# A change to a kernel

A Trainium2 kernel in Tile. Each change is traced through the code before it is run; then its result is given, and at the end why.

## The inputs

From the reference program:

~~~python
D_MODEL = 1024
BATCH = 1
SEQ = 256
DEPTH = 2
N_MIXERS = 2
N_RET_LAYERS = (DEPTH + 1) // 2
N_MLA_LAYERS = DEPTH // 2
MIX_WIDTH = D_MODEL
MEM_LEN = 256
MEM_HEADS = 4
MEM_HEAD_DIM = 64
MEM_WIDTH = MEM_HEADS * MEM_HEAD_DIM
TOK_WIDTH = MIX_WIDTH - MEM_WIDTH
RET_HEADS = 6
RET_DK = 128
RET_DV = TOK_WIDTH // RET_HEADS
RET_CHUNK = 128
RET_IN = 4 * TOK_WIDTH + MEM_WIDTH
MLA_HEADS = 6
MLA_NOPE = 64
MLA_ROPE = 32
MLA_DV = TOK_WIDTH // MLA_HEADS
MLA_Q_RANK = 256
MLA_KV_RANK = 128
MLA_IN = MLA_Q_RANK + MLA_KV_RANK + MLA_ROPE + MEM_WIDTH
MLA_SCALE = (MLA_NOPE + MLA_ROPE) ** -0.5
Q_BLOCK = 128
D_FF = 2816
FFN_RES_WEIGHT = 0.5
ROPE_THETA = 10000.0
NORM_EPS = 1e-6
kernel_name = "hybrid_retention_mla_memory_macaron_encoder"
_drawn_inputs = setup_inputs
def setup_inputs(seed: int = 0) -> dict:
    key = jax.random.key(seed)
    ks = jax.random.split(key, 17)
    f32 = jnp.float32
    def w(k, shape, fan_in):
        return jax.random.normal(k, shape, f32) * (fan_in ** -0.5)
    def gain(k, shape):
        return 1.0 + 0.02 * jax.random.normal(k, shape, f32)
    x = jax.random.normal(ks[0], (BATCH, SEQ, D_MODEL), f32)
    mem = jax.random.normal(ks[1], (BATCH, MEM_LEN, D_MODEL), f32)
    offsets = jax.random.randint(ks[2], (BATCH, 1), 0, 1024, dtype=jnp.int32)
    positions = (offsets + jnp.arange(SEQ, dtype=jnp.int32)[None, :]).astype(jnp.int32)
    base_decay = jnp.log(1.0 - 2.0 ** (-5.0 - jnp.arange(RET_HEADS, dtype=f32)))
    ret_log_decay = base_decay[None, None, :] * (1.0 + 0.05 * jax.random.normal(ks[10], (N_RET_LAYERS, 2, RET_HEADS), f32))
    return {
        "x": x,
        "mem": mem,
        "positions": positions,
        "norm_gains": gain(ks[3], (DEPTH, 6, D_MODEL)),
        "ffn_w_gu": w(ks[4], (DEPTH, 2, D_MODEL, 2 * D_FF), D_MODEL),
        "ffn_w_down": w(ks[5], (DEPTH, 2, D_FF, D_MODEL), D_FF),
        "w_o": w(ks[6], (DEPTH, MIX_WIDTH, D_MODEL), MIX_WIDTH),
        "mem_norm": gain(ks[7], (D_MODEL,)),
        "mem_w_kv": w(ks[8], (DEPTH, D_MODEL, 2 * MEM_WIDTH), D_MODEL),
        "ret_w_in": w(ks[9], (N_RET_LAYERS, D_MODEL, RET_IN), D_MODEL),
        "ret_log_decay": ret_log_decay,
        "ret_head_norm": gain(ks[11], (N_RET_LAYERS, RET_HEADS, RET_DV)),
        "mla_w_in": w(ks[12], (N_MLA_LAYERS, D_MODEL, MLA_IN), D_MODEL),
        "mla_q_norm": gain(ks[13], (N_MLA_LAYERS, MLA_Q_RANK)),
        "mla_kv_norm": gain(ks[14], (N_MLA_LAYERS, MLA_KV_RANK)),
        "mla_w_uq": w(ks[15], (N_MLA_LAYERS, MLA_Q_RANK, MLA_HEADS * (MLA_NOPE + MLA_ROPE)), MLA_Q_RANK),
        "mla_w_ukv": w(ks[16], (N_MLA_LAYERS, MLA_KV_RANK, MLA_HEADS * (MLA_NOPE + MLA_DV)), MLA_KV_RANK),
    }
def setup_inputs(seed=0):
    import zlib
    import numpy as np
    out = dict(_drawn_inputs(seed))
    spreads = {}
    factors = {'mem_norm': 7.669, 'ret_head_norm': 9.759, 'mla_q_norm': 5.77, 'mla_kv_norm': 3.926}
    for name, (base, spread) in spreads.items():
        noise = np.random.default_rng([zlib.crc32(name.encode()), seed]).standard_normal(out[name].shape)
        drawn = base * np.exp(spread * noise) if base else spread * noise
        out[name] = __import__('jax').numpy.asarray(drawn.astype(out[name].dtype))
    for name, factor in factors.items():
        out[name] = (out[name] * factor).astype(out[name].dtype)
    return out
~~~

## The kernel

This version passes the check below. Parts that the changes do not touch are left out, as marked.

~~~python
import math
from contextlib import ExitStack
import concourse.bass as bass
import concourse.tile as tile
from concourse import mybir
from concourse.masks import make_identity
from concourse._compat import with_exitstack
F32 = mybir.dt.float32
BF16 = mybir.dt.bfloat16
F32R = mybir.dt.float32r
I32 = mybir.dt.int32
AF = mybir.ActivationFunctionType
ALU = mybir.AluOpType
AX = mybir.AxisListType
P = 128
DM = 1024
KB = DM // P
FF = 2816
FC = 256
NFC = FF // FC
EPS = 1e-6
RH = 6
MH = 4
TWO_PI = 2.0 * math.pi
@with_exitstack
def kernel_body(ctx, tc, x, mem, positions, norm_gains, ffn_w_gu, ffn_w_down, w_o,
                        mem_norm, mem_w_kv, ret_w_in, ret_log_decay, ret_head_norm,
                        mla_w_in, mla_q_norm, mla_kv_norm, mla_w_uq, mla_w_ukv, inv_freq, out):
    nc = tc.nc
    V, S, G, T = nc.vector, nc.scalar, nc.gpsimd, nc.tensor
    const = ctx.enter_context(tc.tile_pool(name="const", bufs=1))
    wp = ctx.enter_context(tc.tile_pool(name="wp", bufs=9))
    zp = ctx.enter_context(tc.tile_pool(name="zp", bufs=4))
    wk = ctx.enter_context(tc.tile_pool(name="wk", bufs=2))
    sm = ctx.enter_context(tc.tile_pool(name="sm", bufs=3))
    ps = ctx.enter_context(tc.tile_pool(name="ps", bufs=8, space=bass.MemoryType.PSUM))
    ctx.enter_context(tc.manual_schedule(engines={mybir.EngineType.PE}))
    def t2(name, n=512, dt=F32):
        return wk.tile([P, n], dt, name=name, tag="t2", bufs=7)
    def k1(name, n=256, dt=F32):
        return wk.tile([P, n], dt, name=name, tag="k1", bufs=13)
    def esm(name):
        return wk.tile([P, 512], F32, name=name, tag="e", bufs=5)
    def bank():
        return ps.tile([P, 512], F32, name="bank", tag="bank")
    def raw_tile():
        return wp.tile([P, 1024], F32, name="raw", tag="raw", bufs=5)
    def bcast(dst, src):
        nc.scalar.dma_start(out=dst, in_=src.partition_broadcast(P))
    def gain_tile(src, tag):
        g = wk.tile([P, DM], F32, name=tag, tag=tag, bufs=1)
        bcast(g, src)
        return g
    def split(src, hi, lo):
        S.copy(out=hi, in_=src)
        V.tensor_tensor(out=lo, in0=src, in1=hi.bitcast(F32), op=ALU.subtract)
    def weights(src, cols):
        raw = raw_tile()
        dst = raw[:, :cols]
        if len(src.shape) == 3:
            dst = dst.rearrange("p (k n) -> p k n", k=src.shape[1])
        if len(src.shape) == 4:
            dst = dst.rearrange("p (k h n) -> p k h n", k=src.shape[1], h=src.shape[2])
            for k in range(src.shape[1]):
                nc.sync.dma_start(out=dst[:, k], in_=src[:, k])
        else:
            nc.sync.dma_start(out=dst, in_=src)
        wh = wp.tile([P, 1024], F32R, name="wh", tag="wh")
        wl = wp.tile([P, 1024], F32R, name="wl", tag="wl")
        split(raw[:, :cols], wh[:, :cols], wl[:, :cols])
        return wh, wl
    def mm3(dst, ah, al, bh, bl, start, stop):
        T.matmul(out=dst, lhsT=ah, rhs=bh, start=start, stop=False)
        T.matmul(out=dst, lhsT=ah, rhs=bl, start=False, stop=False)
        T.matmul(out=dst, lhsT=al, rhs=bh, start=False, stop=stop)
    def rsqrt(dst, src):
        G.tensor_tensor(out=dst, in0=src, in1=nhalf.broadcast_to(list(src.shape)), op=ALU.pow)
    def rstd_of(halves, scale, eps, tag):
        ss = sm.tile([P, 2], F32, name="ss", tag="ss")
        for i, h in enumerate(halves):
            junk = wk.tile([P, 512], BF16, name="junk", tag="junk", bufs=1)
            S.activation(out=junk[:, :h.shape[1]], in_=h, func=AF.Square, scale=scale,
                         accum_out=ss[:, i:i + 1])
        ms = sm.tile([P, 1], F32, name="ms", tag="ms")
        if len(halves) == 2:
            V.scalar_tensor_tensor(out=ms, in0=ss[:, 0:1], scalar=eps, in1=ss[:, 1:2],
                                   op0=ALU.add, op1=ALU.add)
        else:
            V.tensor_scalar(out=ms, in0=ss[:, 0:1], scalar1=eps, scalar2=None, op0=ALU.add)
        r = sm.tile([P, 1], F32, name=tag, tag=tag)
        rsqrt(r, ms)
        return r
    def transposes(srcs):
        tp = bank()
        for j, s in enumerate(srcs):
            T.transpose(out=tp[:s.shape[1], j * P:(j + 1) * P], in_=s, identity=ident)
        return tp
    def transposed(srcs, dsth, dstl):
        v = transposes(srcs)[:, :len(srcs) * P]
        split(v, dsth, dstl)
    def ztile():
        zh = zp.tile([P, KB * P], F32R, name="zh", tag="zh")
        zl = zp.tile([P, KB * P], F32R, name="zl", tag="zl")
        return zh, zl
    class Z:
        pass
    def halves(a):
        return [a[:, 0:512], a[:, 512:1024]]
    def pre(t, gain):
        z = Z()
        parts = []
        for i in range(2):
            p = t2("z")
            V.tensor_tensor(out=p, in0=halves(xt[t])[i], in1=halves(gain)[i], op=ALU.mult)
            parts.append(p)
        z.r = rstd_of(halves(xt[t]), 1.0 / 32.0, EPS, "rstd")
        def put():
            z.h, z.l = ztile()
            for i in range(2):
                transposed([parts[i][:, j * P:(j + 1) * P] for j in range(4)], halves(z.h)[i], halves(z.l)[i])
        z.put = put
        return z
    def post(t, accs, gain, half, next_gain):
        ys = []
        for i in range(2):
            y = t2("y")
            V.tensor_tensor(out=y, in0=accs[i], in1=halves(gain)[i], op=ALU.mult)
            ys.append(y)
        r = rstd_of(accs, 1.0 / 16.0 if half else 1.0 / 32.0, (4.0 if half else 1.0) * EPS, "prs")
        for i in range(2):
            xx = halves(xt[t])[i]
            V.scalar_tensor_tensor(out=xx, in0=ys[i], scalar=r, in1=xx, op0=ALU.mult, op1=ALU.add)
            if next_gain is None:
                nc.sync.dma_start(out=out[0, t * P:(t + 1) * P, i * 512:(i + 1) * 512], in_=xx)
        return None if next_gain is None else pre(t, next_gain)
    def ffn(l, j, zs, gains, extra=()):
        wgu, wd = ffn_w_gu[l, j], ffn_w_down[l, j]
        gu_w, d_w, act, at = {}, {}, {}, {}
        accs = [[None, None], [None, None]]
        extra = dict(extra)
        def load_gu(c):
            gu_w[c] = [weights(wgu[2 * u * P:(2 * u + 2) * P, :]
                               .rearrange("(k p) (h f) -> p k h f", p=P, h=2)[:, :, :, c * FC:(c + 1) * FC],
                               1024) for u in range(KB // 2)]
        def load_d(c):
            d_w[c] = [weights(wd[c * FC + b * P:c * FC + (b + 1) * P, :], 1024) for b in range(2)]
        def gu(t, c, part=None):
            z = zs[t]
            if c not in gu_w:
                load_gu(c)
            if part != 1:
                act[t, c] = bank()
            p = act[t, c]
            for k in range(KB) if part is None else range(part * 4, part * 4 + 4):
                wh, wl = gu_w[c][k // 2]
                n = slice((k % 2) * 512, (k % 2 + 1) * 512)
                m = slice(k * P, (k + 1) * P)
                mm3(p, z.h[:, m], z.l[:, m], wh[:, n], wl[:, n], k == 0, k == KB - 1)
            if part == 0:
                return
            s = k1("s")
            S.activation(out=s, in_=p[:, 0:FC], func=AF.Silu, scale=z.r)
            a = k1("a")
            V.scalar_tensor_tensor(out=a, in0=p[:, FC:2 * FC], scalar=z.r, in1=s,
                                   op0=ALU.mult, op1=ALU.mult)
            act[t, c] = a
        def tr(t, c):
            a = act.pop((t, c))
            ah, al = k1("ah", FC, F32R), k1("al", FC, F32R)
            transposed([a[:, 0:P], a[:, P:2 * P]], ah, al)
            at[t, c] = ah, al
        def down(t, c, hs=(0, 1)):
            if c not in d_w:
                load_d(c)
            ah, al = at[t, c]
            for i in hs:
                if c == 0:
                    accs[t][i] = bank()
                for b in range(2):
                    wh, wl = d_w[c][b]
                    n = slice(i * 512, (i + 1) * 512)
                    m = slice(b * P, (b + 1) * P)
                    mm3(accs[t][i], ah[:, m], al[:, m], wh[:, n], wl[:, n],
                        c == 0 and b == 0, c == NFC - 1 and b == 1)
        C = NFC - 1
        gu(0, 0)
        gu(0, 1)
        tr(0, 0)
        zs[1].put()
        gu(1, 0)
        down(0, 0)
        tr(0, 1)
        gu(1, 1)
        tr(1, 0)
        down(0, 1)
        gu(0, 2)
        down(1, 0)
        tr(1, 1)
        tr(0, 2)
        gu(1, 2)
        down(1, 1)
        down(0, 2)
        tr(1, 2)
        for c in range(3, C):
            gu(0, c)
            down(1, c - 1)
            tr(0, c)
            gu(1, c)
            if c == 4:
                gain_post, next_gain = gains()
            if c in extra:
                extra[c]()
            if c < C - 1:
                down(0, c)
                tr(1, c)
        gu(0, C)
        down(0, C - 1)
        tr(1, C - 1)
        tr(0, C)
        gu(1, C, 0)
        down(0, C)
        z0 = post(0, accs[0], gain_post, True, next_gain)
        gu(1, C, 1)
        down(1, C - 1, (0,))
        tr(1, C)
        down(1, C - 1, (1,))
# ... lines 227 to 229 left out
    class OutProj:
        def __init__(self, l, cs, order):
            self.l, self.cs, self.order, self.w = l, cs, order, {}
            self.accs = [None, None]
            self.done = [0, 0]
        def __call__(self, t, n=1, last=False):
            blks = self.order[self.done[t]:self.done[t] + n]
            for k in blks:
# ... lines 238 to 241 left out
            ch, cl = self.cs[t]
            its = [(k, i) for i in range(2) for k in blks] if last else [(k, i) for k in blks for i in range(2)]
            for k, i in its:
                wh, wl = self.w[k]
                m = slice(k * P, (k + 1) * P)
                c = slice(i * 512, (i + 1) * 512)
                mm3(self.accs[t][i], ch[:, m], cl[:, m], wh[:, c], wl[:, c],
                    k == self.order[0], k == self.order[-1])
            self.done[t] += len(blks)
    class Mem:
        def __init__(self, l):
            self.l = l
        def load(self, mt):
            if mt == 0:
                self.gain = raw_tile()
                bcast(self.gain, mem_norm)
                self.T = [ztile(), ztile()]
            parts = []
            for i in range(2):
                m_ = t2("m")
                nc.scalar.dma_start(out=m_, in_=mem[0, mt * P:(mt + 1) * P, i * 512:(i + 1) * 512])
                parts.append(m_)
            r = rstd_of(parts, 1.0 / 32.0, EPS, "rstd")
            for i in range(2):
                V.scalar_tensor_tensor(out=parts[i], in0=parts[i], scalar=r, in1=halves(self.gain)[i],
                                       op0=ALU.mult, op1=ALU.mult)
            self.parts = parts
        def put(self, mt):
            for i in range(2):
                tp = transposes([self.parts[i][:, j * P:(j + 1) * P] for j in range(4)])
                sub = lambda a: a.rearrange("p (j m) -> p j m", j=4)[:, :, mt * P:(mt + 1) * P]
                split(tp.rearrange("p (j m) -> p j m", j=4), sub(self.T[i][0]), sub(self.T[i][1]))
        def keys(self):
            self.w = [weights(mem_w_kv[self.l, 2 * u * P:(2 * u + 2) * P, :]
                              .rearrange("(k p) n -> p k n", p=P), 1024) for u in range(4)]
            self.mkT = wk.tile([P, 2, 256], F32, name="mkT", tag="mkT", bufs=1)
            p = bank()
            for b in range(2):
                for k in range(KB):
                    wh, wl = self.w[k // 2]
                    n = slice((k % 2) * 512 + b * P, (k % 2) * 512 + (b + 1) * P)
                    m = slice((k % 4) * 256, (k % 4 + 1) * 256)
                    th, tl = self.T[k // 4]
# ... lines 285 to 287 left out
        def values(self):
            self.mv = wk.tile([P, 2, 256], F32, name="mv", tag="mvv", bufs=1)
            p = bank()
            for mt in range(2):
                for k in range(KB):
                    wh, wl = self.w[k // 2]
                    n = slice((k % 2) * 512 + 256, (k % 2) * 512 + 512)
                    m = slice((k % 4) * 256 + mt * P, (k % 4) * 256 + (mt + 1) * P)
                    th, tl = self.T[k // 4]
                    mm3(p[:, mt * 256:(mt + 1) * 256], th[:, m], tl[:, m], wh[:, n], wl[:, n],
                        k == 0, k == KB - 1)
            S.copy(out=self.mv.rearrange("p b m -> p (b m)"), in_=p)
    def put_T(o, cs, blk):
        for t in range(2):
            m = slice(blk * P, (blk + 1) * P)
            split(o[:, t * P:(t + 1) * P], cs[t][0][:, m], cs[t][1][:, m])
    class Head:
        def __init__(self, scale, q, k, v, rows, done):
            self.scale, self.q, self.k, self.v, self.rows, self.done = scale, q, k, v, rows, done
        def scores(self):
            sc = bank()
            for t in range(2):
                T.matmul(out=sc[:, t * 256:(t + 1) * 256], lhsT=self.q(t), rhs=self.k(), start=True, stop=True)
            v = sc.rearrange("p (n m) -> p n m", n=2)
            nb = sm.tile([P, 2], F32, name="nb", tag="nb")
            V.tensor_reduce(out=nb, in_=v, axis=AX.X, op=ALU.max)
            V.tensor_scalar(out=nb, in0=nb, scalar1=-self.scale, scalar2=None, op0=ALU.mult)
            e = self.e = esm("e")
            su = sm.tile([P, 2], F32, name="su", tag="su")
            for i in range(2):
                S.activation(out=e[:, i * 256:(i + 1) * 256], in_=v[:, i, :], func=AF.Exp, scale=self.scale,
                             bias=nb[:, i:i + 1], accum_out=su[:, i:i + 1])
            rs = sm.tile([P, 2], F32, name="rs", tag="rs")
            V.reciprocal(out=rs, in_=su)
            for i in range(2):
                V.tensor_scalar(out=e[:, i * 256:(i + 1) * 256], in0=e[:, i * 256:(i + 1) * 256],
                                scalar1=rs[:, i:i + 1], scalar2=None, op0=ALU.mult)
        def trans(self):
            tp = transposes([self.e[:, (t * 2 + m) * P:(t * 2 + m + 1) * P] for m in range(2) for t in range(2)])
            self.pT = esm("pT")
            S.copy(out=self.pT, in_=tp)
        def values(self):
            o, rows = self.done[0](), self.rows
            for m in range(2):
                T.matmul(out=o[rows, 0:256], lhsT=self.v(m), rhs=self.pT[:, m * 256:(m + 1) * 256],
                         start=m == 0, stop=m == 1)
            self.done[1](o)
    def mem_heads(mem_kv, qmT, cs):
        res = []
        for pr in range(2):
            hold = []
            def get(hold=hold):
                if not hold:
                    hold.append(bank())
                return hold[0]
            for hh in range(2):
                rows = slice(hh * 64, (hh + 1) * 64)
                res.append(Head(
                    64 ** -0.5,
                    lambda t, rows=rows, pr=pr: qmT[rows, pr, t * P:(t + 1) * P],
                    lambda rows=rows, pr=pr: mem_kv.mkT[rows, pr, :],
                    lambda m, c=(2 * pr + hh) * 64: mem_kv.mv[:, m, c:c + 64],
                    rows,
                    (get, (lambda o, pr=pr: put_T(o, cs, 6 + pr)) if hh else (lambda o: None))))
        return res
    def qm_tile():
        return wk.tile([P, 2, 256], F32, name="qmT", tag="qmT", bufs=1)
    def qm_put(qm, t, qmT):
        tp = transposes([qm[:, 0:P], qm[:, P:2 * P]])
        S.copy(out=qmT[:, :, t * P:(t + 1) * P], in_=tp[:, 0:256].rearrange("p (b q) -> p b q", b=2))
    def project(z, units, width, c0=0):
        p = bank()
        for k in range(KB):
            wh, wl, off = units[k]
            m = slice(k * P, (k + 1) * P)
            n = slice(off + c0, off + c0 + width)
            mm3(p[:, :width], z.h[:, m], z.l[:, m], wh[:, n], wl[:, n], k == 0, k == KB - 1)
        return p
    def rope_tables(n, src, name):
        invb = k1("invb", n)
        bcast(invb, src)
        c1 = 6.28125
        c2 = TWO_PI - c1
        c2 -= c2 % 2 ** -21
        c3 = TWO_PI - c1 - c2
        tabs = []
        for t in range(2):
            ang = k1("ang", n)
            V.tensor_scalar(out=ang, in0=invb, scalar1=posf[:, t:t + 1], scalar2=None, op0=ALU.mult)
            tab = const.tile([P, 2, 2 * n], F32, name=f"{name}{t}")
            for which in range(2):
                kk = k1("kk", n)
                V.tensor_scalar(out=kk, in0=ang, scalar1=1.0 / TWO_PI,
                                scalar2=0.25 if which == 0 else 0.0, op0=ALU.mult, op1=ALU.add)
                V.tensor_scalar(out=kk, in0=kk, scalar1=12582912.0, scalar2=None, op0=ALU.add)
                V.tensor_scalar(out=kk, in0=kk, scalar1=-12582912.0, scalar2=None, op0=ALU.add)
                rr = k1("rr", n)
                prev = ang
                for cst in (c1, c2, c3):
                    V.scalar_tensor_tensor(out=rr, in0=kk, scalar=-cst, in1=prev, op0=ALU.mult, op1=ALU.add)
                    prev = rr
                if which == 0:
                    V.tensor_scalar(out=rr, in0=rr, scalar1=math.pi / 2, scalar2=None, op0=ALU.add)
                lim = 3.1415925
                V.tensor_scalar(out=rr, in0=rr, scalar1=lim, scalar2=-lim, op0=ALU.min, op1=ALU.max)
                if which == 0:
                    S.activation(out=tab[:, 0, 0:n], in_=rr, func=AF.Sin)
                    V.tensor_copy(out=tab[:, 0, n:2 * n], in_=tab[:, 0, 0:n])
                else:
                    S.activation(out=tab[:, 1, n:2 * n], in_=rr, func=AF.Sin)
                    V.tensor_scalar(out=tab[:, 1, 0:n], in0=tab[:, 1, n:2 * n], scalar1=-1.0, scalar2=None,
                                    op0=ALU.mult)
            tabs.append(tab)
        return tabs
    def rope(src, dst, heads, half, tab, tmp):
        c = tab[:, 0, :].unsqueeze(1).broadcast_to([P, heads, 2 * half])
        s0 = tab[:, 1, 0:half].unsqueeze(1).broadcast_to([P, heads, half])
        s1 = tab[:, 1, half:2 * half].unsqueeze(1).broadcast_to([P, heads, half])
        V.tensor_tensor(out=tmp[:, :, 0:half], in0=src[:, :, half:2 * half], in1=s0, op=ALU.mult)
        V.tensor_tensor(out=tmp[:, :, half:2 * half], in0=src[:, :, 0:half], in1=s1, op=ALU.mult)
        V.tensor_tensor(out=dst, in0=src, in1=c, op=ALU.mult)
        V.tensor_tensor(out=dst, in0=dst, in1=tmp, op=ALU.add)
    def heads_view(a, h):
        return a.rearrange("p (h d) -> p h d", h=h)
    def retention(zs, mkv, gains):
        w = ret_w_in[0]
        units = {}
        def load(key):
            if key in units:
                return units[key]
            kind, g = key
            res = []
            for u in range(4):
                rows = w[2 * u * P:(2 * u + 2) * P, :]
                if kind == "qm":
                    wh, wl = weights(rows[:, 3072:3328].rearrange("(k p) n -> p k n", p=P), 512)
                    width = 256
                else:
                    base = 0 if kind == "qk" else 1536
                    wh, wl = weights(rows[:, base:base + 1536].rearrange("(k p) (h f) -> p k h f", p=P, h=2)
                                     [:, :, :, g * 256:(g + 1) * 256], 1024)
                    width = 512
                res += [(wh, wl, 0), (wh, wl, width)]
            units[key] = res
            return res
        vs, gs, qkT, qr_, pTs, ypair, yns = {}, {}, {}, {}, {}, {}, {}
        cs = [None, None]
        def qk(g, t):
            p = project(zs[t], load(("qk", g)), 512)
            q = t2("qk")
            S.activation(out=q, in_=p, func=AF.Copy, scale=zs[t].r)
            qr, tmp = t2("qr"), t2("tmp")
            rope(heads_view(q, 4), heads_view(qr, 4), 4, 64, rtab[t], heads_view(tmp, 4))
            qr_[g, t] = qr
        def qk_put(g, t):
            if t == 0:
                qkT[g] = wk.tile([P, 4, 256], F32, name="qkT", tag="A", bufs=2)
            tp = transposes([qr_[g, t][:, j * P:(j + 1) * P] for j in range(4)])
            S.copy(out=qkT[g][:, :, t * P:(t + 1) * P], in_=heads_view(tp, 4))
        def vg(g, t):
            r = zs[t].r
            p = project(zs[t], load(("vg", g)), 512)
            v = k1("v")
            S.activation(out=v, in_=p[:, 0:256], func=AF.Copy, scale=r)
            vs[g, t] = v
            nr = sm.tile([P, 1], F32, name="nr", tag="nr")
            V.tensor_scalar(out=nr, in0=r, scalar1=-1.0, scalar2=None, op0=ALU.mult)
            ex = k1("ex")
            S.activation(out=ex, in_=p[:, 256:512], func=AF.Exp, scale=nr)
            gg = k1("g")
            V.scalar_tensor_tensor(out=gg, in0=p[:, 256:512], scalar=r, in1=hnorm[:, g * 256:(g + 1) * 256],
                                   op0=ALU.mult, op1=ALU.mult)
            V.tensor_scalar(out=ex, in0=ex, scalar1=1.0, scalar2=None, op0=ALU.add)
            V.reciprocal(out=ex, in_=ex)
            V.tensor_tensor(out=gg, in0=gg, in1=ex, op=ALU.mult)
            gs[g, t] = gg
        def scores(g):
            for hh in range(2):
                h = 2 * g + hh
                dec = wk.tile([P, 512], F32, name="dec", tag="dec", bufs=2)
                V.tensor_scalar(out=dec, in0=dB, scalar1=lgb[:, RH + h:RH + h + 1], scalar2=None, op0=ALU.mult)
                V.scalar_tensor_tensor(out=dec, in0=dA, scalar=lgb[:, h:h + 1], in1=dec,
                                       op0=ALU.mult, op1=ALU.add)
                S.activation(out=dec, in_=dec, func=AF.Exp)
                sc = bank()
                for s in range(2):
                    T.matmul(out=sc[:, s * 256:(s + 1) * 256], lhsT=qkT[g][:, 2 + hh, s * P:(s + 1) * P],
                             rhs=qkT[g][:, hh, :], start=True, stop=True)
                pT = esm("pTr")
                V.scalar_tensor_tensor(out=pT, in0=sc, scalar=P ** -0.5, in1=dec, op0=ALU.mult, op1=ALU.mult)
                pTs[g, hh] = pT
        def values(g):
            yp = bank()
            for hh in range(2):
                for t in range(2):
                    for s in range(2):
                        T.matmul(out=yp[:, t * 256 + hh * P:t * 256 + (hh + 1) * P],
                                 lhsT=pTs[g, hh][:, s * 256 + t * P:s * 256 + (t + 1) * P],
                                 rhs=vs[g, s][:, hh * P:(hh + 1) * P], start=s == 0, stop=s == 1)
            for t in range(2):
                mv_ = sm.tile([P, 2, 2], F32, name="mv", tag="mv")
                for hh in range(2):
                    st = sm.tile([P, 6], F32, name="st", tag="st")
                    V.bn_stats(out=st, in_=yp[:, t * 256 + hh * P:t * 256 + (hh + 1) * P])
                    V.bn_aggr(out=mv_[:, hh, :], in_=st)
                ve = sm.tile([P, 2], F32, name="ve", tag="ve")
                V.tensor_scalar(out=ve, in0=mv_[:, :, 1], scalar1=EPS, scalar2=None, op0=ALU.add)
                rs = sm.tile([P, 2], F32, name="lrs", tag="lrs")
                rsqrt(rs, ve)
                yn = k1("yn")
                for hh in range(2):
                    V.tensor_scalar(out=yn[:, hh * P:(hh + 1) * P],
                                    in0=yp[:, t * 256 + hh * P:t * 256 + (hh + 1) * P],
                                    scalar1=mv_[:, hh, 0:1], scalar2=rs[:, hh:hh + 1],
                                    op0=ALU.subtract, op1=ALU.mult)
                V.tensor_tensor(out=yn, in0=yn, in1=gs[g, t], op=ALU.mult)
                yns[g, t] = yn
        def y_put(g, t):
            sl = slice(g * 256, (g + 1) * 256)
            yn = yns[g, t]
            transposed([yn[:, 0:P], yn[:, P:2 * P]], cs[t][0][:, sl], cs[t][1][:, sl])
        qms = {}
        def qm(t):
            p = project(zs[t], load(("qm", 0)), 256)
            qms[t] = k1("qm")
            S.activation(out=qms[t], in_=p[:, 0:256], func=AF.Copy, scale=zs[t].r)
        mkv.keys()
        zs[0].put()
        mkv.values()
        qm(0)
        qk(0, 0)
        zs[1].put()
        qmT = qm_tile()
        qm_put(qms[0], 0, qmT)
        qm(1)
# ... lines 523 to 525 left out
        M = mem_heads(mkv, qmT, cs)
        hnorm = raw_tile()[:, 0:RH * P]
        bcast(hnorm, ret_head_norm[0].rearrange("h d -> (h d)"))
        qk_put(0, 0)
        vg(0, 0)
        dd = raw_tile()
        di = t2("di", 512, I32)
        G.iota(out=di, pattern=[[-P, 2], [1, 256]], base=0, channel_multiplier=-1)
        dA, dB = dd[:, 0:512], dd[:, 512:1024]
        V.tensor_copy(out=dA, in_=di)
        V.tensor_scalar(out=dB, in0=dA, scalar1=-1.0, scalar2=0.0, op0=ALU.mult, op1=ALU.max)
        V.tensor_scalar(out=dA, in0=dA, scalar1=0.0, scalar2=None, op0=ALU.max)
        M[0].scores()
        qk_put(0, 1)
        vg(0, 1)
        M[1].scores()
        scores(0)
# ... lines 543 to 547 left out
        qk_put(1, 0)
        vg(1, 0)
        M[0].values()
        M[1].values()
        M[2].scores()
        qk_put(1, 1)
        y_put(0, 0)
        y_put(0, 1)
        vg(1, 1)
        M[3].scores()
        scores(1)
        gain_post, next_gain = gains()
        qk(2, 0)
        M[2].trans()
# ... lines 562 to 564 left out
        qk_put(2, 0)
        vg(2, 0)
        M[2].values()
        M[3].values()
        qk_put(2, 1)
        y_put(1, 0)
        y_put(1, 1)
        vg(2, 1)
        scores(2)
        W = OutProj(0, cs, [0, 1, 6, 7, 2, 3, 4, 5])
        W(0, 4)
# ... lines 576 to 579 left out
        W(1, 1)
        W(0, 2, True)
        z0 = post(0, W.accs[0], gain_post, False, next_gain)
        y_put(2, 1)
        W(1, 2)
        W(1, 2, True)
        z1 = post(1, W.accs[1], gain_post, False, next_gain)
        return [z0, z1]
    def mla(zs, mkv, gains):
        NQ = 416
        SC = 96 ** -0.5
        gc = wk.tile([P, 384], F32, name="gc", tag="dec", bufs=2)
        bcast(gc[:, 0:256], mla_q_norm[0])
        bcast(gc[:, 256:384], mla_kv_norm[0])
        qT = wk.tile([P, RH, 256], F32, name="mqT", tag="A", bufs=2)
        kT = wk.tile([P, RH, 256], F32, name="mkTT", tag="A", bufs=2)
# ... lines 596 to 599 left out
        def lat(t):
# ... lines 601 to 612 left out
            kr = krs[t] = wk.tile([P, 32], F32, name="kr", tag="kr", bufs=2)
            krt = wk.tile([P, 96], F32, name="krt", tag="krt", bufs=2)
            rope(heads_view(la[:, 384:416], 1), heads_view(kr, 1), 1, 16, mtab[t], heads_view(krt[:, 0:32], 1))
            lats[t] = cn
        def lat_put(t):
            cTs[t] = [k1("cT", 256, F32R) for _ in range(4)]
            cn = lats[t]
            transposed([cn[:, j * P:(j + 1) * P] for j in range(2)], cTs[t][0], cTs[t][1])
            transposed([cn[:, 256:384]], cTs[t][2][:, 0:P], cTs[t][3][:, 0:P])
        def qm(t):
            p = project(zs[t], units, 256, NQ)
            qms[t] = k1("qm")
            S.activation(out=qms[t], in_=p[:, 0:256], func=AF.Copy, scale=zs[t].r)
        def up_q(t, i):
# ... lines 627 to 634 left out
            qs = qs_[t, i] = wk.tile([P, 3, 96], F32, name="qs", tag="s2", bufs=2)
            S.copy(out=qs, in_=heads_view(p[:, :288], 3))
            tmp = wk.tile([P, 96], F32, name="krt", tag="krt", bufs=2)
            rope(qs[:, :, 64:96], qs[:, :, 64:96], 3, 16, mtab[t], heads_view(tmp, 3))
        def q_put(t, i):
            tp = transposes([qs_[t, i][:, j, :] for j in range(3)])
            S.copy(out=qT[0:96, 3 * i:3 * i + 3, t * P:(t + 1) * P], in_=heads_view(tp[0:96, 0:384], 3))
        def up_kv(t, i):
# ... lines 643 to 653 left out
            ks = ks_[t, i] = wk.tile([P, 2, 96], F32, name="ks", tag="s2", bufs=2)
# ... lines 655 to 658 left out
        def k_put(t, i):
            tp = transposes([ks_[t, i][:, j, :] for j in range(2)])
            S.copy(out=kT[0:96, 2 * i:2 * i + 2, t * P:(t + 1) * P], in_=heads_view(tp[0:96, 0:256], 2))
# ... lines 662 to 676 left out
        M = mem_heads(mkv, qmT, cs)
# ... lines 678 to 706 left out
        def head(h):
            return Head(SC, lambda t: qT[0:96, h, t * P:(t + 1) * P], lambda: kT[0:96, h, :],
                        lambda m: vv[m, h // 2][:, (h % 2) * P:(h % 2 + 1) * P], slice(0, P),
                        (bank, lambda o: put_T(o, cs, h)))
        H = M + [head(h) for h in range(RH)]
        W = OutProj(1, cs, [6, 7, 0, 1, 2, 3, 4, 5])
# ... lines 713 to 725 left out
        W(1, 1)
        W(0, 2, True)
        z0 = post(0, W.accs[0], gain_post, False, next_gain)
        W(1, 2)
        W(1, 2, True)
        z1 = post(1, W.accs[1], gain_post, False, next_gain)
        return [z0, z1]
    ident = const.tile([P, P], F32, name="ident")
    nhalf = const.tile([P, 1], F32, name="nhalf")
    xt = [const.tile([P, DM], F32, name=f"x{t}") for t in range(2)]
    for t in range(2):
        for i in range(2):
            nc.sync.dma_start(out=halves(xt[t])[i], in_=x[0, t * P:(t + 1) * P, i * 512:(i + 1) * 512])
        if t == 0:
            g0 = gain_tile(norm_gains[0, 0], "gpre")
    make_identity(nc, ident)
    V.memset(nhalf, -0.5)
    def gpre(l, j):
        return gain_tile(norm_gains[l, j], "gpre")
    def gpost(l, j):
        return gain_tile(norm_gains[l, j], "gpost")
    zs = [pre(0, g0), pre(1, g0)]
    posf = const.tile([P, 2], F32, name="posf")
    lgb = const.tile([P, 2 * RH], F32, name="lgb")
    mtab, rtab = [], []
    def tables():
        posi = const.tile([P, 2], I32, name="posi")
        nc.scalar.dma_start(out=posi, in_=positions.rearrange("o (t p) -> p (o t)", p=P))
        V.tensor_copy(out=posf, in_=posi)
        rtab.extend(rope_tables(64, inv_freq[0:64], "rtab"))
        mtab.extend(rope_tables(16, inv_freq[64:80], "mtab"))
        bcast(lgb, ret_log_decay[0].rearrange("a h -> (a h)"))
    def mem_extra(m):
        def first():
            m.load(0)
        def second():
            m.put(0)
            m.load(1)
        def third():
            m.put(1)
        return {6: first, 7: second, 8: third}
    zs[0].put()
    m0 = Mem(0)
    zs = ffn(0, 0, zs, lambda: (gpost(0, 1), gpre(0, 2)), {3: tables, **mem_extra(m0)})
    zs = retention(zs, m0, lambda: (gpost(0, 3), gpre(0, 4)))
    zs[0].put()
    zs = ffn(0, 1, zs, lambda: (gpost(0, 5), gpre(1, 0)))
    zs[0].put()
    m1 = Mem(1)
    zs = ffn(1, 0, zs, lambda: (gpost(1, 1), gpre(1, 2)), mem_extra(m1))
    zs = mla(zs, m1, lambda: (gpost(1, 3), gpre(1, 4)))
    zs[0].put()
    ffn(1, 1, zs, lambda: (gpost(1, 5), None))
_INS = ['x', 'mem', 'positions', 'norm_gains', 'ffn_w_gu', 'ffn_w_down', 'w_o', 'mem_norm', 'mem_w_kv',
        'ret_w_in', 'ret_log_decay', 'ret_head_norm', 'mla_w_in', 'mla_q_norm', 'mla_kv_norm',
        'mla_w_uq', 'mla_w_ukv']
_OUTS = [((1, 256, 1024), 'float32')]
def kernel(**inputs):
# ... lines 784 to 787 left out
    from concourse.bass_utils import run_bass_kernel_spmd as _run
    nc = _bacc.Bacc("TRN2", target_bir_lowering=False, num_devices=1)
    arrays, args = {}, []
    ins = {name: _np.ascontiguousarray(inputs[name]) for name in _INS}
    def inv(dim):
        e = _np.arange(0, dim, 2, dtype=_np.float32) / _np.float32(dim)
        return _np.float32(1.0) / _np.power(_np.float32(10000.0), e)
    ins["inv_freq"] = _np.concatenate([inv(128), inv(32)]).astype(_np.float32)
    for name, a in ins.items():
        arrays[f"in_{name}_dram"] = a
        args.append(nc.dram_tensor(f"in_{name}_dram", a.shape, _mybir.dt.from_np(a.dtype), kind="ExternalInput").ap())
    for i, (shape, dtype) in enumerate(_OUTS):
        dt = _mybir.dt.from_np(_np.dtype(dtype))
        args.append(nc.dram_tensor(f"out_{i}_dram", shape, dt, kind="ExternalOutput").ap())
# ... lines 802 to 807 left out
~~~

## The check

Each version is built for the chip and then run in the instruction-level simulator with its race detector on. The run must end, and the outputs must be finite and agree with the reference within bounds. A version can fail by a data race, a semaphore race, a deadlock, NaN or inf, wrong values, a read of memory that it has not written, or a refusal by the build. The simulator fills memory that was never written with NaN and refuses most reads of bytes that still belong to an earlier tile. Tile gives a tile its slot at its first write; tiles of one tag take their slots in the order in which the code first writes them, while other ready work may be reordered; a deadlock over slots is found when the kernel is built. The race detector takes semaphore waits and drains, with what follows from them, as order. Queue order serves between TensorE's matmuls and transposes, except in the row-tile case below; on another engine it does not order a compute instruction's write after an earlier compute instruction's read, whatever the distance. It also counts as data races, when nothing orders them, two engines on one PSUM bank and 32-partition quadrant, reads included; two matmuls from different row tiles of one tiling mode into one bank and quadrant; and two Pool instructions in which different Q7 cores both read or both write the same 16 partitions, the cores being counted from each operand's start partition. A wait on an engine's compute instruction covers its earlier compute instructions. Most reads of SBUF or PSUM bytes last written under another tensor's name are refused, padding included.

## Change 1, to the kernel above

~~~diff
--- before.py
+++ after.py
@@ -46,7 +46,7 @@
     def raw_tile():
         return wp.tile([P, 1024], F32, name="raw", tag="raw", bufs=5)
     def bcast(dst, src):
-        nc.scalar.dma_start(out=dst, in_=src.partition_broadcast(P))
+        nc.sync.dma_start(out=dst, in_=src.partition_broadcast(P))
     def gain_tile(src, tag):
         g = wk.tile([P, DM], F32, name=tag, tag=tag, bufs=1)
         bcast(g, src)
@@ -113,11 +113,11 @@
             p = t2("z")
             V.tensor_tensor(out=p, in0=halves(xt[t])[i], in1=halves(gain)[i], op=ALU.mult)
             parts.append(p)
-        z.r = rstd_of(halves(xt[t]), 1.0 / 32.0, EPS, "rstd")
         def put():
             z.h, z.l = ztile()
             for i in range(2):
                 transposed([parts[i][:, j * P:(j + 1) * P] for j in range(4)], halves(z.h)[i], halves(z.l)[i])
+            z.r = rstd_of(halves(xt[t]), 1.0 / 32.0, EPS, "rstd")
         z.put = put
         return z
     def post(t, accs, gain, half, next_gain):
@@ -133,7 +133,7 @@
             if next_gain is None:
                 nc.sync.dma_start(out=out[0, t * P:(t + 1) * P, i * 512:(i + 1) * 512], in_=xx)
         return None if next_gain is None else pre(t, next_gain)
-    def ffn(l, j, zs, gains, extra=()):
+    def ffn(l, j, zs, gains, extra=(), first=False):
         wgu, wd = ffn_w_gu[l, j], ffn_w_down[l, j]
         gu_w, d_w, act, at = {}, {}, {}, {}
         accs = [[None, None], [None, None]]
@@ -183,25 +183,37 @@
                     mm3(accs[t][i], ah[:, m], al[:, m], wh[:, n], wl[:, n],
                         c == 0 and b == 0, c == NFC - 1 and b == 1)
         C = NFC - 1
-        gu(0, 0)
-        gu(0, 1)
-        tr(0, 0)
-        zs[1].put()
-        gu(1, 0)
-        down(0, 0)
-        tr(0, 1)
-        gu(1, 1)
-        tr(1, 0)
-        down(0, 1)
-        gu(0, 2)
-        down(1, 0)
-        tr(1, 1)
-        tr(0, 2)
-        gu(1, 2)
-        down(1, 1)
-        down(0, 2)
-        tr(1, 2)
-        for c in range(3, C):
+        if first:
+            gu(0, 0)
+            zs[1].put()
+            gu(1, 0, 0)
+            tr(0, 0)
+            gu(1, 0, 1)
+            c0 = 1
+            down(0, 0)
+            tr(1, 0)
+        else:
+            gu(0, 0)
+            gu(0, 1, 0)
+            tr(0, 0)
+            gu(0, 1, 1)
+            zs[1].put()
+            down(0, 0)
+            gu(1, 0)
+            tr(0, 1)
+            gu(1, 1)
+            tr(1, 0)
+            down(0, 1)
+            gu(0, 2)
+            down(1, 0)
+            tr(1, 1)
+            tr(0, 2)
+            gu(1, 2)
+            down(1, 1)
+            down(0, 2)
+            tr(1, 2)
+            c0 = 3
+        for c in range(c0, C):
             gu(0, c)
             down(1, c - 1)
             tr(0, c)
@@ -259,7 +271,7 @@
             parts = []
             for i in range(2):
                 m_ = t2("m")
-                nc.scalar.dma_start(out=m_, in_=mem[0, mt * P:(mt + 1) * P, i * 512:(i + 1) * 512])
+                nc.sync.dma_start(out=m_, in_=mem[0, mt * P:(mt + 1) * P, i * 512:(i + 1) * 512])
                 parts.append(m_)
             r = rstd_of(parts, 1.0 / 32.0, EPS, "rstd")
             for i in range(2):
@@ -363,42 +375,45 @@
             n = slice(off + c0, off + c0 + width)
             mm3(p[:, :width], z.h[:, m], z.l[:, m], wh[:, n], wl[:, n], k == 0, k == KB - 1)
         return p
-    def rope_tables(n, src, name):
-        invb = k1("invb", n)
-        bcast(invb, src)
+    NI = 64 + 16
+    def rope_angles():
+        posi = sm.tile([P, 2], I32, name="posi", tag="posi", bufs=1)
+        nc.sync.dma_start(out=posi, in_=positions.rearrange("o (t p) -> p (o t)", p=P))
+        posf = sm.tile([P, 2], F32, name="posf", tag="posf", bufs=1)
+        V.tensor_copy(out=posf, in_=posi)
+        invb = k1("invb", NI)
+        nc.sync.dma_start(out=invb, in_=inv_freq.partition_broadcast(P))
         c1 = 6.28125
         c2 = TWO_PI - c1
         c2 -= c2 % 2 ** -21
         c3 = TWO_PI - c1 - c2
-        tabs = []
+        ang, kk, rr = t2("ang", 2 * NI), t2("kk", 4 * NI), t2("rr", 4 * NI)
         for t in range(2):
-            ang = k1("ang", n)
-            V.tensor_scalar(out=ang, in0=invb, scalar1=posf[:, t:t + 1], scalar2=None, op0=ALU.mult)
-            tab = const.tile([P, 2, 2 * n], F32, name=f"{name}{t}")
-            for which in range(2):
-                kk = k1("kk", n)
-                V.tensor_scalar(out=kk, in0=ang, scalar1=1.0 / TWO_PI,
-                                scalar2=0.25 if which == 0 else 0.0, op0=ALU.mult, op1=ALU.add)
-                V.tensor_scalar(out=kk, in0=kk, scalar1=12582912.0, scalar2=None, op0=ALU.add)
-                V.tensor_scalar(out=kk, in0=kk, scalar1=-12582912.0, scalar2=None, op0=ALU.add)
-                rr = k1("rr", n)
-                prev = ang
-                for cst in (c1, c2, c3):
-                    V.scalar_tensor_tensor(out=rr, in0=kk, scalar=-cst, in1=prev, op0=ALU.mult, op1=ALU.add)
-                    prev = rr
-                if which == 0:
-                    V.tensor_scalar(out=rr, in0=rr, scalar1=math.pi / 2, scalar2=None, op0=ALU.add)
-                lim = 3.1415925
-                V.tensor_scalar(out=rr, in0=rr, scalar1=lim, scalar2=-lim, op0=ALU.min, op1=ALU.max)
-                if which == 0:
-                    S.activation(out=tab[:, 0, 0:n], in_=rr, func=AF.Sin)
-                    V.tensor_copy(out=tab[:, 0, n:2 * n], in_=tab[:, 0, 0:n])
-                else:
-                    S.activation(out=tab[:, 1, n:2 * n], in_=rr, func=AF.Sin)
-                    V.tensor_scalar(out=tab[:, 1, 0:n], in0=tab[:, 1, n:2 * n], scalar1=-1.0, scalar2=None,
-                                    op0=ALU.mult)
-            tabs.append(tab)
-        return tabs
+            V.tensor_scalar(out=ang[:, t * NI:(t + 1) * NI], in0=invb, scalar1=posf[:, t:t + 1], scalar2=None,
+                            op0=ALU.mult)
+        for i, shift in enumerate((0.25, 0.0)):
+            V.tensor_scalar(out=kk[:, i * 2 * NI:(i + 1) * 2 * NI], in0=ang, scalar1=1.0 / TWO_PI,
+                            scalar2=shift, op0=ALU.mult, op1=ALU.add)
+        V.tensor_scalar(out=kk, in0=kk, scalar1=12582912.0, scalar2=None, op0=ALU.add)
+        V.tensor_scalar(out=kk, in0=kk, scalar1=-12582912.0, scalar2=None, op0=ALU.add)
+        for i in range(2):
+            sl = slice(i * 2 * NI, (i + 1) * 2 * NI)
+            V.scalar_tensor_tensor(out=rr[:, sl], in0=kk[:, sl], scalar=-c1, in1=ang, op0=ALU.mult, op1=ALU.add)
+        for c in (c2, c3):
+            V.scalar_tensor_tensor(out=rr, in0=kk, scalar=-c, in1=rr, op0=ALU.mult, op1=ALU.add)
+        V.tensor_scalar(out=rr[:, 0:2 * NI], in0=rr[:, 0:2 * NI], scalar1=math.pi / 2, scalar2=None, op0=ALU.add)
+        lim = 3.1415925
+        V.tensor_scalar(out=rr, in0=rr, scalar1=lim, scalar2=-lim, op0=ALU.min, op1=ALU.max)
+        return rr
+    def rope_tables(rr):
+        v = rr.rearrange("p (w t n) -> p w t n", w=2, t=2)
+        for t in range(2):
+            for tabs, n0, n in ((rtab, 0, 64), (mtab, 64, 16)):
+                tab = const.tile([P, 2, 2 * n], F32, name=f"tab{n}_{t}")
+                S.activation(out=tab[:, :, n:2 * n], in_=v[:, :, t, n0:n0 + n], func=AF.Sin)
+                V.tensor_copy(out=tab[:, 0, 0:n], in_=tab[:, 0, n:2 * n])
+                V.tensor_scalar(out=tab[:, 1, 0:n], in0=tab[:, 1, n:2 * n], scalar1=-1.0, scalar2=None, op0=ALU.mult)
+                tabs.append(tab)
     def rope(src, dst, heads, half, tab, tmp):
         c = tab[:, 0, :].unsqueeze(1).broadcast_to([P, heads, 2 * half])
         s0 = tab[:, 1, 0:half].unsqueeze(1).broadcast_to([P, heads, half])
@@ -450,31 +465,47 @@
             v = k1("v")
             S.activation(out=v, in_=p[:, 0:256], func=AF.Copy, scale=r)
             vs[g, t] = v
-            nr = sm.tile([P, 1], F32, name="nr", tag="nr")
-            V.tensor_scalar(out=nr, in0=r, scalar1=-1.0, scalar2=None, op0=ALU.mult)
-            ex = k1("ex")
-            S.activation(out=ex, in_=p[:, 256:512], func=AF.Exp, scale=nr)
+            rh = sm.tile([P, 1], F32, name="rh", tag="rh")
+            V.tensor_scalar(out=rh, in0=r, scalar1=0.5, scalar2=None, op0=ALU.mult)
+            th = k1("th")
+            S.activation(out=th, in_=p[:, 256:512], func=AF.Tanh, scale=rh)
             gg = k1("g")
-            V.scalar_tensor_tensor(out=gg, in0=p[:, 256:512], scalar=r, in1=hnorm[:, g * 256:(g + 1) * 256],
+            V.scalar_tensor_tensor(out=gg, in0=p[:, 256:512], scalar=rh, in1=hnorm[:, g * 256:(g + 1) * 256],
                                    op0=ALU.mult, op1=ALU.mult)
-            V.tensor_scalar(out=ex, in0=ex, scalar1=1.0, scalar2=None, op0=ALU.add)
-            V.reciprocal(out=ex, in_=ex)
-            V.tensor_tensor(out=gg, in0=gg, in1=ex, op=ALU.mult)
+            V.scalar_tensor_tensor(out=gg, in0=th, scalar=1.0, in1=gg, op0=ALU.add, op1=ALU.mult)
             gs[g, t] = gg
+        dist = []
+        def distances():
+            di = t2("di", 3 * P, I32)
+            G.iota(out=di, pattern=[[1, 3 * P]], base=-P, channel_multiplier=-1)
+            d = raw_tile()
+            V.tensor_copy(out=d[:, 0:3 * P], in_=di)
+            V.tensor_scalar(out=d[:, 384:512], in0=d[:, P:2 * P], scalar1=0.0, scalar2=None, op0=ALU.max)
+            V.tensor_scalar(out=d[:, 512:640], in0=d[:, P:2 * P], scalar1=-1.0, scalar2=0.0, op0=ALU.mult, op1=ALU.max)
+            dist.append(d)
+        def decay(h):
+            d = dist[0]
+            dec = wk.tile([P, 3 * P], F32, name="dec", tag="dec", bufs=2)
+            arg = dec[:, P:2 * P]
+            V.tensor_scalar(out=arg, in0=d[:, 512:640], scalar1=lgb[:, RH + h:RH + h + 1], scalar2=None, op0=ALU.mult)
+            V.scalar_tensor_tensor(out=arg, in0=d[:, 384:512], scalar=lgb[:, h:h + 1], in1=arg,
+                                   op0=ALU.mult, op1=ALU.add)
+            S.activation(out=dec[:, 0:P], in_=d[:, 0:P], func=AF.Exp, scale=nlgb[:, h:h + 1])
+            S.activation(out=dec[:, 2 * P:3 * P], in_=d[:, 2 * P:3 * P], func=AF.Exp, scale=lgb[:, h:h + 1])
+            S.activation(out=arg, in_=arg, func=AF.Exp)
+            return dec
         def scores(g):
             for hh in range(2):
-                h = 2 * g + hh
-                dec = wk.tile([P, 512], F32, name="dec", tag="dec", bufs=2)
-                V.tensor_scalar(out=dec, in0=dB, scalar1=lgb[:, RH + h:RH + h + 1], scalar2=None, op0=ALU.mult)
-                V.scalar_tensor_tensor(out=dec, in0=dA, scalar=lgb[:, h:h + 1], in1=dec,
-                                       op0=ALU.mult, op1=ALU.add)
-                S.activation(out=dec, in_=dec, func=AF.Exp)
+                dec = decay(2 * g + hh)
                 sc = bank()
                 for s in range(2):
                     T.matmul(out=sc[:, s * 256:(s + 1) * 256], lhsT=qkT[g][:, 2 + hh, s * P:(s + 1) * P],
                              rhs=qkT[g][:, hh, :], start=True, stop=True)
                 pT = esm("pTr")
-                V.scalar_tensor_tensor(out=pT, in0=sc, scalar=P ** -0.5, in1=dec, op0=ALU.mult, op1=ALU.mult)
+                for s in range(2):
+                    V.scalar_tensor_tensor(out=pT[:, s * 256:(s + 1) * 256], in0=sc[:, s * 256:(s + 1) * 256],
+                                           scalar=P ** -0.5, in1=dec[:, P - s * P:3 * P - s * P],
+                                           op0=ALU.mult, op1=ALU.mult)
                 pTs[g, hh] = pT
         def values(g):
             yp = bank()
@@ -494,12 +525,13 @@
                 V.tensor_scalar(out=ve, in0=mv_[:, :, 1], scalar1=EPS, scalar2=None, op0=ALU.add)
                 rs = sm.tile([P, 2], F32, name="lrs", tag="lrs")
                 rsqrt(rs, ve)
+                nm = sm.tile([P, 2], F32, name="nm", tag="nm")
+                V.scalar_tensor_tensor(out=nm, in0=mv_[:, :, 0], scalar=-1.0, in1=rs, op0=ALU.mult, op1=ALU.mult)
                 yn = k1("yn")
                 for hh in range(2):
-                    V.tensor_scalar(out=yn[:, hh * P:(hh + 1) * P],
-                                    in0=yp[:, t * 256 + hh * P:t * 256 + (hh + 1) * P],
-                                    scalar1=mv_[:, hh, 0:1], scalar2=rs[:, hh:hh + 1],
-                                    op0=ALU.subtract, op1=ALU.mult)
+                    S.activation(out=yn[:, hh * P:(hh + 1) * P],
+                                 in_=yp[:, t * 256 + hh * P:t * 256 + (hh + 1) * P],
+                                 func=AF.Identity, scale=rs[:, hh:hh + 1], bias=nm[:, hh:hh + 1])
                 V.tensor_tensor(out=yn, in0=yn, in1=gs[g, t], op=ALU.mult)
                 yns[g, t] = yn
         def y_put(g, t):
@@ -515,8 +547,8 @@
         zs[0].put()
         mkv.values()
         qm(0)
+        zs[1].put()
         qk(0, 0)
-        zs[1].put()
         qmT = qm_tile()
         qm_put(qms[0], 0, qmT)
         qm(1)
@@ -528,13 +560,7 @@
         bcast(hnorm, ret_head_norm[0].rearrange("h d -> (h d)"))
         qk_put(0, 0)
         vg(0, 0)
-        dd = raw_tile()
-        di = t2("di", 512, I32)
-        G.iota(out=di, pattern=[[-P, 2], [1, 256]], base=0, channel_multiplier=-1)
-        dA, dB = dd[:, 0:512], dd[:, 512:1024]
-        V.tensor_copy(out=dA, in_=di)
-        V.tensor_scalar(out=dB, in0=dA, scalar1=-1.0, scalar2=0.0, op0=ALU.mult, op1=ALU.max)
-        V.tensor_scalar(out=dA, in0=dA, scalar1=0.0, scalar2=None, op0=ALU.max)
+        distances()
         M[0].scores()
         qk_put(0, 1)
         vg(0, 1)
@@ -551,9 +577,9 @@
         M[1].values()
         M[2].scores()
         qk_put(1, 1)
+        vg(1, 1)
         y_put(0, 0)
         y_put(0, 1)
-        vg(1, 1)
         M[3].scores()
         scores(1)
         gain_post, next_gain = gains()
@@ -567,9 +593,9 @@
         M[2].values()
         M[3].values()
         qk_put(2, 1)
+        vg(2, 1)
         y_put(1, 0)
         y_put(1, 1)
-        vg(2, 1)
         scores(2)
         W = OutProj(0, cs, [0, 1, 6, 7, 2, 3, 4, 5])
         W(0, 4)
@@ -740,21 +766,22 @@
             g0 = gain_tile(norm_gains[0, 0], "gpre")
     make_identity(nc, ident)
     V.memset(nhalf, -0.5)
+    S.activation(out=sm.tile([P, 1], F32, name="warm", tag="ms"), in_=nhalf, func=AF.Silu)
     def gpre(l, j):
         return gain_tile(norm_gains[l, j], "gpre")
     def gpost(l, j):
         return gain_tile(norm_gains[l, j], "gpost")
     zs = [pre(0, g0), pre(1, g0)]
-    posf = const.tile([P, 2], F32, name="posf")
     lgb = const.tile([P, 2 * RH], F32, name="lgb")
+    nlgb = const.tile([P, RH], F32, name="nlgb")
     mtab, rtab = [], []
+    angles = []
     def tables():
-        posi = const.tile([P, 2], I32, name="posi")
-        nc.scalar.dma_start(out=posi, in_=positions.rearrange("o (t p) -> p (o t)", p=P))
-        V.tensor_copy(out=posf, in_=posi)
-        rtab.extend(rope_tables(64, inv_freq[0:64], "rtab"))
-        mtab.extend(rope_tables(16, inv_freq[64:80], "mtab"))
+        angles.append(rope_angles())
+    def tables2():
+        rope_tables(angles.pop())
         bcast(lgb, ret_log_decay[0].rearrange("a h -> (a h)"))
+        V.tensor_scalar(out=nlgb, in0=lgb[:, RH:2 * RH], scalar1=-1.0, scalar2=None, op0=ALU.mult)
     def mem_extra(m):
         def first():
             m.load(0)
@@ -766,7 +793,7 @@
         return {6: first, 7: second, 8: third}
     zs[0].put()
     m0 = Mem(0)
-    zs = ffn(0, 0, zs, lambda: (gpost(0, 1), gpre(0, 2)), {3: tables, **mem_extra(m0)})
+    zs = ffn(0, 0, zs, lambda: (gpost(0, 1), gpre(0, 2)), {3: tables, 4: tables2, **mem_extra(m0)}, first=True)
     zs = retention(zs, m0, lambda: (gpost(0, 3), gpre(0, 4)))
     zs[0].put()
     zs = ffn(0, 1, zs, lambda: (gpost(0, 5), gpre(1, 0)))
~~~

### Trace

1. The diff, in order.
 - `bcast`: queue changes from `nc.scalar` to `nc.sync`.
 - `pre`: `z.r` (tag `rstd`, 3 slots) is now set inside `put`.
 - `ffn`: a `first` flag; with it a new opening and `c0 = 1`. Without it, `gu(0, 1)` is halved around `tr(0, 0)`, and `down(0, 0)` now precedes `gu(1, 0)`. Touches tags `wh`/`wl` (9), `raw` (5), `bank` (8).
 - `Mem.load`: queue change.
 - `rope_angles`/`rope_tables`: tags `posi`, `posf`, `k1`, `t2`; const tables renamed `tab{n}_{t}`.
 - `vg`: tanh form of the gate, tags `rh`, `k1`.
 - `distances`, `decay`, `scores`: a 384-wide band replaces 512 columns; tags `raw`, `dec`.
 - `values(g)`: normalisation goes to ScalarE with bias `nm`.
 - Retention order: `zs[1].put()` and `vg` move earlier.
 - `warm` activation, `nlgb`, `tables2`, `first=True`.

2. Is `z.r` set before each read? `gu(0, ...)` follows `zs[0].put()` in the main body; `gu(1, ...)` follows `zs[1].put()` in both openings. In retention `qm(0)` follows `zs[0].put()`, and `qk(0, 1)` and `qm(1)` come after the moved `zs[1].put()`. `xt[t]` is rewritten only in `post(t)`, which runs before `pre`. In the `rstd` tag z0, z1 and one `Mem.load` tile make three; that last tile is freed by its `scalar_tensor_tensor`, so the second load finds a slot. Closed for the printed callers; the openings of `mla` are partly left out.

3. The `first` opening: does each chunk get done once? `gu(0,0)`, `gu(1,0)` in halves, `down(0,0)`, `tr(1,0)`. Trip c=1: `gu(0,1)`, `down(1,0)`, `tr(0,1)`, `gu(1,1)`, `down(0,1)`, `tr(1,1)`. Trip c=5 has the same shape. Trip c=9 (C=10) skips `down(0,9)` and `tr(1,9)`, which the tail does. The `wh` slots: chunk 0 takes 4; `gu(1, 0, 1)` is issued before `down(0, 0)` asks for 2, total 6. `gu(0,1)` can reuse the first 4, since both their readers precede it. Peak at c=1 is 4+2 plus 2 for `d_w[1]`. No excess over 9.

4. The other opening, used by `ffn(0, 1, ...)`, `ffn(1, 0, ...)` and `ffn(1, 1, ...)`. The `wh` slots by hand, `bufs=9` from `wp`, no override in `name="wh", tag="wh"`:
 - `gu(0, 0)` calls `load_gu(0)`: `for u in range(KB // 2)` gives 4 tiles, slots 1 to 4.
 - `gu(0, 1, 0)` calls `load_gu(1)`: 4 more, slots 5 to 8. `gu(0, 1, 1)` finds them loaded.
 - `tr(0, 0)` and `zs[1].put()` take no `wh`.
 - `down(0, 0)` calls `load_d(0)`: `for b in range(2)` gives 2 tiles. The first takes slot 9; the second is the tenth.

5. Which of the earlier eight can be free when the tenth is first written? `gu_w[0]` is read by `gu(0, 0)` and by `gu(1, 0)`. `gu_w[1]` is read by `gu(0, 1)` and `gu(1, 1)`. `d_w[0][0]` is read by `down(0, 0)` and `down(1, 0)`. A slot is released only after all accessors of its tile. So the earliest release of any of the nine is that of `gu_w[0]` tiles, on the matmuls of `gu(1, 0)`.

6. Can `gu(1, 0)` run before `down(0, 0)`? TensorE is listed in `tc.manual_schedule(engines={mybir.EngineType.PE})`, so its work stays in the order written, and the new text writes `down(0, 0)` then `gu(1, 0)`. In `down`, `for b in range(2)` unpacks `wh, wl = d_w[c][b]`; at i=0, b=1 its `mm3` reads the tenth tile. The cycle: that matmul waits for `split` into tile ten; `split` waits for a slot; the slot waits for `gu(1, 0)`; `gu(1, 0)` stands behind that matmul on TensorE. `wl` repeats the same count.

7. Does the old order show the same count? It had `gu(1, 0)` before `down(0, 0)`, so the four tiles of `gu_w[0]` were released with no need of `d_w[0]`. Ten tiles were then asked for, but the tenth had a slot coming. The passing code therefore agrees with a limit of 9, and the move removes precisely the release it relied on.

8. Banks in this opening up to `down(0, 0)`: `act[0,0]`, freed by Silu and the gate; `act[0,1]`; `tr`; two from `put`; two accumulators. Well inside 8, so PSUM is not the limit.

9. Rope: `kk` and `rr` are 4·80 = 320 columns, matching `"p (w t n) -> p w t n"`; both ranges of `kk` are written before the joint adds. Each `tab` writes `n:2n` of both rows, then `0:n`. In `tables2` the angles arrive one trip after `tables`. Sound.

10. Decay: `iota` gives column j−128−p. Columns 0–127 are negative, and `nlgb` times them equals `lgb[RH+h]` times the magnitude. s=0 reads `dec[:, 128:384]`, distance f−p; s=1 reads `dec[:, 0:256]`, distance f−128−p. Both match the old `pattern=[[-P, 2], [1, 256]]`. `d` columns 384–640 are written before use.

11. Gate: 0.5·r·p·(1+tanh(r·p/2)) equals r·p·sigmoid(r·p). `nm` is −mean·rs, so Identity gives (y−mean)·rs; the Trainium skill page on ScalarE states `func(scale * in + bias)` with per-partition operands. ScalarE may read PSUM. `warm` writes a tile no one reads, from `nhalf` already set.

12. Weighing. The arithmetic hunks close. The slot cycle in the unflagged opening follows from ten tiles on nine slots and the fixed TensorE order, and does not depend on timing. The hidden lines of `ffn` come after this point. Slot deadlocks are found at build, before any data is produced, so the forecast is a deadlock over `wh`/`wl` in `ffn(0, 1, ...)`.

Verdict before the run: it deadlocks (chance of passing: 4 in 100).

### Result

The version deadlocked.

~~~text
DeadlockException: Deadlock detected!
Tile wh_3383 (needed by I-3385, InstTensorCopy from kernel.py::55) is waiting for a slot of tag 'wh' (without tag= or offset=, a tile's tag is its name) of pool 'wp' (bufs=9); all of that tag's slots are held by wh_3232, wh_3239, wh_3246, wh_3253, wh_3289, wh_3296, wh_3303, wh_3310, wh_3377.
Tile gpost_5487 (needed by I-5488, InstDMACopy from kernel.py::49) is waiting for a slot of tag 'gpost' (without tag= or offset=, a tile's tag is its name) of pool 'wk' (bufs=1); all of that tag's slots are held by gpost_3895.
Tile gpre_5489 (needed by I-5490, InstDMACopy from kernel.py::49) is waiting for a slot of tag 'gpre' (without tag= or offset=, a tile's tag is its name) of pool 'wk' (bufs=1); all of that tag's slots are held by gpre_3897.
Tile raw_3511 (needed by I-3512, InstDMACopy from kernel.py::65) is waiting for a slot of tag 'raw' (without tag= or offset=, a tile's tag is its name) of pool 'wp' (bufs=5); all of that tag's slots are held by raw_3381, raw_3473, raw_3479, raw_3497, raw_3504.
If the tiles on a line above must be live at the same time, raise bufs= for their tag or give some of them another tag.
  line 829, in kernel: with _tile.TileContext(nc) as tc:
~~~

## Trying a fix

Steps 4 to 6 found it: in the unflagged opening `wh_3383` is the tenth tile. The nine holders are the eight `gu_w` tiles and `wh_3377`, the first of `d_w[0]`. The repair must put `gu(1, 0)` ahead of `down(0, 0)` again, keeping the halved `gu(0, 1)`.

~~~diff
--- before.py
+++ after.py
@@ -199,6 +199,6 @@
             gu(0, 1, 1)
             zs[1].put()
+            gu(1, 0)
             down(0, 0)
-            gu(1, 0)
             tr(0, 1)
             gu(1, 1)
~~~

With `gu(1, 0)` first, the four `gu_w[0]` tiles have all their readers before `down(0, 0)`, so the tenth `wh` and `wl` tiles get slots. The flagged opening never passes nine. `act[1, 0]` adds a bank earlier, but the count stays below 8. In retention, the earlier `vg` keeps two `yn` tiles longer within 13 `k1` slots. The remaining risk is a second fault hidden behind the build failure, in lines left out of `mla` or in the new rope and decay code. Chance of passing: 87 in 100.

The patched version passed the check.

The pass confirms that writing `gu(1, 0)` before `down(0, 0)` cures the deadlock, and shows no second fault; the patched version was not run on a chip. It adds no order beyond that of the passing kernel, and gives up only the earlier place of `down(0, 0)`. The halved `gu(0, 1)` and the other hunks stay. No run tested those hunks one by one. The word "must" in the plan of the fix was too strong: the message also names a higher `bufs=` for the tag, which no run here tried.

## Why change 1 failed

A tile beyond `bufs` needs the release of a held tile that does not wait on it. The rule comes from slots freed only after a tile's last access, and from the written order that `tc.manual_schedule(engines={mybir.EngineType.PE})` keeps on TensorE. Before the change, `gu(1, 0)` stood ahead of `down(0, 0)`, so the chunk 0 weights could be released without `d_w[0]`.

On a chip. The build stops while the instructions are being ordered, so no program exists and nothing reaches a chip.

The trace in hindsight. The forecast was right. Step 6 decided it, on the counts of steps 4 and 5.

One loose count: step 3 says "Peak at c=1 is 4+2 plus 2 for `d_w[1]`". In the written order `down(1, 0)` ends the use of `d_w[0]` before `down(0, 1)` asks for `d_w[1]`, so only 4 + 2 must be held at once and 8 is an overcount. Its conclusion still holds, since `gu(1, 0, 1)` precedes `gu(0, 1)`.

Step 2 left the openings of `mla` open. The patched version keeps the hunks of steps 2 and 9 to 11 and passed, so none of them failed the check, left-out lines included.

To carry over. When calls that take tiles of one tag are reordered on an engine kept in written order, count the tag's tiles up to each new first write. For each tile beyond `bufs`, check that another held tile can be released: its last use must neither wait on the new tile nor stand, on that engine, behind a use of the new tile.
